# Earlier split of the second channel weights, a projection begun before the last transposes, and narrower padding memsets at the start of the channel phase

A Trainium2 kernel in raw Bass, reviewed for correctness before it was run.

## The reference

~~~python
import math
import jax, jax.numpy as jnp
from jax import lax
import numpy as np
D_MODEL = 1024
BATCH = 1
SEQ = 256
DEPTH = 1
DEC_BATCH = 1
DEC_SEQ = 1024
PAST_LEN = 128
A_HEADS = 8
A_HEAD_DIM = 64
A_WIDTH = A_HEADS * A_HEAD_DIM
A_CONV = 5
A_CHUNK = 64
B_GROUPS = ((128, 1), (512, 4), (2048, 16))
B_HEADS_PER_GROUP = 4
B_HEADS = B_HEADS_PER_GROUP * len(B_GROUPS)
B_HEAD_DIM = 64
B_WIDTH = B_HEADS * B_HEAD_DIM
B_OUT_WIDTH = B_HEADS_PER_GROUP * B_HEAD_DIM
B_BLOCK = 64
N_EXPERTS = 16
D_EXPERT = 1024
CAPACITY_FACTOR = 2
EPS = 1e-6
NEG = -1e30
SPLIT_POINTS = (3 * A_WIDTH,
                4 * A_WIDTH,
                4 * A_WIDTH + 2 * A_HEADS,
                4 * A_WIDTH + 4 * A_HEADS,
                4 * A_WIDTH + 4 * A_HEADS + 3 * B_WIDTH)
IN_WIDTH = 4 * A_WIDTH + 4 * A_HEADS + 3 * B_WIDTH + 2 * D_MODEL
kernel_name = "hybrid_deltanet_dilated_attn_ec_moe_encoder"
def rmsnorm(x, g):
    xf = x.astype(jnp.float32)
    y = xf * lax.rsqrt(jnp.mean(xf * xf, axis=-1, keepdims=True) + EPS)
    return (y * g.astype(jnp.float32)).astype(x.dtype)
def l2norm(x):
    xf = x.astype(jnp.float32)
    return xf * lax.rsqrt(jnp.sum(xf * xf, axis=-1, keepdims=True) + EPS)
def alibi_slopes():
    return jnp.asarray(2.0 ** (-8.0 * np.arange(1, B_HEADS + 1) / B_HEADS), dtype=jnp.float32)
def centred_depthwise_conv(x, w):
    c = x.shape[-1]
    pad = (A_CONV - 1) // 2
    return lax.conv_general_dilated(x, w.astype(x.dtype)[:, None, :], window_strides=(1,),
                                    padding=[(pad, pad)], dimension_numbers=('NWC', 'WIO', 'NWC'),
                                    feature_group_count=c)
def gated_delta_chunked(q, k, v, g, beta):
    bn, s, h, dk = q.shape
    dv = v.shape[-1]
    n = s // A_CHUNK
    f32 = jnp.float32
    def to_chunks(t):
        return t.astype(f32).reshape(bn, n, A_CHUNK, h, -1).transpose(1, 0, 3, 2, 4)
    qc = to_chunks(q) * (dk ** -0.5)
    kc, vc = to_chunks(k), to_chunks(v)
    gc = g.astype(f32).reshape(bn, n, A_CHUNK, h).transpose(1, 0, 3, 2)
    bc = beta.astype(f32).reshape(bn, n, A_CHUNK, h).transpose(1, 0, 3, 2)
    gcum = jnp.cumsum(gc, axis=-1)
    idx = jnp.arange(A_CHUNK)
    causal = idx[:, None] >= idx[None, :]
    strict = idx[:, None] > idx[None, :]
    decay = jnp.where(causal, jnp.exp(jnp.minimum(gcum[..., :, None] - gcum[..., None, :], 0.0)), 0.0)
    kb = kc * bc[..., None]
    lower = jnp.where(strict, jnp.einsum('nbhcd,nbhed->nbhce', kb, kc) * decay, 0.0)
    tmat = lower + jnp.eye(A_CHUNK, dtype=f32)
    rhs = jnp.concatenate([vc * bc[..., None], kb * jnp.exp(gcum)[..., None]], axis=-1)
    sol = lax.linalg.triangular_solve(tmat, rhs, left_side=True, lower=True, unit_diagonal=True)
    u, w = sol[..., :dv], sol[..., dv:]
    attn_intra = jnp.where(causal, jnp.einsum('nbhcd,nbhed->nbhce', qc, kc) * decay, 0.0)
    def step(state, inp):
        q_i, k_i, u_i, w_i, a_i, g_i = inp
        v_new = u_i - jnp.einsum('bhcd,bhdv->bhcv', w_i, state)
        o = (jnp.einsum('bhcd,bhdv->bhcv', q_i * jnp.exp(g_i)[..., None], state)
             + jnp.einsum('bhce,bhev->bhcv', a_i, v_new))
        g_last = g_i[..., -1]
        state = (state * jnp.exp(g_last)[..., None, None]
                 + jnp.einsum('bhcd,bhcv->bhdv', k_i * jnp.exp(g_last[..., None] - g_i)[..., None], v_new))
        return state, o
    state0 = jnp.zeros((bn, h, dk, dv), f32)
    _, o = lax.scan(step, state0, (qc, kc, u, w, attn_intra, gcum))
    return o.transpose(1, 0, 3, 2, 4).reshape(bn, s, h, dv)
def dilated_window_attention(q, k, v, window, dilation, slopes):
    bn, s, h, dh = q.shape
    side = window // (2 * dilation)
    length = s // dilation
    nb = -(-length // B_BLOCK)
    lp = nb * B_BLOCK
    bd = bn * dilation
    def to_phases(t):
        t = t.astype(jnp.float32).reshape(bn, length, dilation, h, dh).transpose(0, 2, 1, 3, 4)
        return jnp.pad(t.reshape(bd, length, h, dh), ((0, 0), (0, lp - length), (0, 0), (0, 0)))
    def neighbours(t):
        tb = jnp.pad(t, ((0, 0), (B_BLOCK, B_BLOCK), (0, 0), (0, 0))).reshape(bd, nb + 2, B_BLOCK, h, dh)
        return jnp.concatenate([tb[:, :-2], tb[:, 1:-1], tb[:, 2:]], axis=2)
    qb = to_phases(q).reshape(bd, nb, B_BLOCK, h, dh)
    kb = neighbours(to_phases(k))
    vb = neighbours(to_phases(v))
    qpos = jnp.arange(nb)[:, None] * B_BLOCK + jnp.arange(B_BLOCK)[None, :]
    kpos = (jnp.arange(nb)[:, None] - 1) * B_BLOCK + jnp.arange(3 * B_BLOCK)[None, :]
    delta = kpos[:, None, :] - qpos[:, :, None]
    valid = (jnp.abs(delta) <= side) & (kpos[:, None, :] >= 0) & (kpos[:, None, :] < length)
    dist = (jnp.abs(delta) * dilation).astype(jnp.float32)
    scores = (jnp.einsum('bnqhd,bnkhd->bhnqk', qb, kb) * (dh ** -0.5)
              - slopes[:, None, None, None] * dist)
    scores = jnp.where(valid, scores, NEG)
    lse = jax.nn.logsumexp(scores, axis=-1)
    p = jnp.exp(scores - lse[..., None])
    o = jnp.einsum('bhnqk,bnkhd->bnqhd', p, vb).reshape(bd, lp, h, dh)[:, :length]
    lse = lse.transpose(0, 2, 3, 1).reshape(bd, lp, h)[:, :length]
    o = o.reshape(bn, dilation, length, h, dh).transpose(0, 2, 1, 3, 4).reshape(bn, s, h, dh)
    lse = lse.reshape(bn, dilation, length, h).transpose(0, 2, 1, 3).reshape(bn, s, h)
    return o, lse
def token_mixer(hn, w_in, conv_w, a_log, dt_bias, a_norm, w_proj_a, w_proj_b, w_out):
    bn, s, _ = hn.shape
    dt = hn.dtype
    proj = jnp.einsum('bsd,dc->bsc', hn, w_in)
    qkv_a, z, beta_raw, alpha_raw, qkv_b, gates = jnp.split(proj, SPLIT_POINTS, axis=-1)
    qkv_a = jax.nn.silu(centred_depthwise_conv(qkv_a, conv_w))
    qa, ka, va = [t.reshape(bn, s, A_HEADS, A_HEAD_DIM) for t in jnp.split(qkv_a, 3, axis=-1)]
    qa, ka = l2norm(qa), l2norm(ka)
    beta = jax.nn.sigmoid(beta_raw.astype(jnp.float32)).reshape(bn, s, 2, A_HEADS)
    g = (-jnp.exp(a_log.astype(jnp.float32))
         * jax.nn.softplus(alpha_raw.astype(jnp.float32).reshape(bn, s, 2, A_HEADS) + dt_bias.astype(jnp.float32)))
    o_fwd = gated_delta_chunked(qa, ka, va, g[:, :, 0], beta[:, :, 0])
    flip = lambda t: jnp.flip(t, axis=1)
    o_bwd = flip(gated_delta_chunked(flip(qa), flip(ka), flip(va), flip(g[:, :, 1]), flip(beta[:, :, 1])))
    oa = rmsnorm(o_fwd + o_bwd, a_norm) * jax.nn.silu(z.astype(jnp.float32).reshape(bn, s, A_HEADS, A_HEAD_DIM))
    ya = jnp.einsum('bsc,cd->bsd', oa.reshape(bn, s, A_WIDTH).astype(dt), w_proj_a)
    qb, kb, vb = [t.reshape(bn, s, B_HEADS, B_HEAD_DIM) for t in jnp.split(qkv_b, 3, axis=-1)]
    slopes = alibi_slopes()
    outs, lses = [], []
    for gi, (window, dilation) in enumerate(B_GROUPS):
        hs = slice(gi * B_HEADS_PER_GROUP, (gi + 1) * B_HEADS_PER_GROUP)
        o_g, lse_g = dilated_window_attention(qb[:, :, hs], kb[:, :, hs], vb[:, :, hs], window, dilation, slopes[hs])
        outs.append(o_g)
        lses.append(lse_g)
    weights = jax.nn.softmax(jnp.stack(lses, axis=0), axis=0)
    ob = jnp.sum(weights[..., None] * jnp.stack(outs, axis=0), axis=0)
    yb = jnp.einsum('bsc,cd->bsd', ob.reshape(bn, s, B_OUT_WIDTH).astype(dt), w_proj_b)
    gate_a, gate_b = jnp.split(jax.nn.sigmoid(gates), 2, axis=-1)
    return jnp.einsum('bsd,de->bse', gate_a * ya + gate_b * yb, w_out)
def expert_choice_ffn(hn, w_router, w_gate, w_up, w_down):
    bn, s, d = hn.shape
    t = bn * s
    cap = (CAPACITY_FACTOR * t) // N_EXPERTS
    xt = hn.reshape(t, d)
    aff = jax.nn.softmax(jnp.einsum('td,de->te', xt, w_router).astype(jnp.float32), axis=-1)
    gate, idx = lax.top_k(aff.T, cap)
    xe = xt[idx]
    hdn = jax.nn.silu(jnp.einsum('ecd,edf->ecf', xe, w_gate)) * jnp.einsum('ecd,edf->ecf', xe, w_up)
    ye = jnp.einsum('ecf,efd->ecd', hdn, w_down) * gate[..., None].astype(hn.dtype)
    y = jnp.zeros_like(xt).at[idx.reshape(-1)].add(ye.reshape(-1, d))
    return y.reshape(bn, s, d)
def run_trunk(x, norm_mix, w_in, conv_w, a_log, dt_bias, a_norm, w_proj_a, w_proj_b, w_out,
              norm_ffn, w_router, w_gate, w_up, w_down, norm_final):
    for l in range(DEPTH):
        x = x + token_mixer(rmsnorm(x, norm_mix[l]), w_in[l], conv_w[l], a_log[l], dt_bias[l], a_norm[l],
                            w_proj_a[l], w_proj_b[l], w_out[l])
        x = x + expert_choice_ffn(rmsnorm(x, norm_ffn[l]), w_router[l], w_gate[l], w_up[l], w_down[l])
    return rmsnorm(x, norm_final)
def setup_inputs(seed: int = 0) -> dict:
    key = jax.random.key(seed)
    ks = jax.random.split(key, 20)
    f32 = jnp.float32
    nrm = lambda k, shape, scale: jax.random.normal(k, shape, f32) * scale
    dt0 = jnp.exp(jax.random.uniform(ks[6], (DEPTH, 2, A_HEADS), f32, math.log(1e-3), math.log(1e-1)))
    return {
        "x_prompt": nrm(ks[0], (BATCH, SEQ, D_MODEL), 1.0),
        "x_sample": nrm(ks[1], (DEC_BATCH, DEC_SEQ, D_MODEL), 1.0),
        "norm_mix": 1.0 + nrm(ks[2], (DEPTH, D_MODEL), 0.02),
        "w_in": nrm(ks[3], (DEPTH, D_MODEL, IN_WIDTH), D_MODEL ** -0.5),
        "conv_w": nrm(ks[4], (DEPTH, A_CONV, 3 * A_WIDTH), A_CONV ** -0.5),
        "a_log": jnp.log(jax.random.uniform(ks[5], (DEPTH, 2, A_HEADS), f32, 1.0, 16.0)),
        "dt_bias": dt0 + jnp.log(-jnp.expm1(-dt0)),
        "a_norm": 1.0 + nrm(ks[7], (DEPTH, A_HEAD_DIM), 0.02),
        "w_proj_a": nrm(ks[8], (DEPTH, A_WIDTH, D_MODEL), A_WIDTH ** -0.5),
        "w_proj_b": nrm(ks[9], (DEPTH, B_OUT_WIDTH, D_MODEL), B_OUT_WIDTH ** -0.5),
        "w_out": nrm(ks[10], (DEPTH, D_MODEL, D_MODEL), D_MODEL ** -0.5),
        "norm_ffn": 1.0 + nrm(ks[11], (DEPTH, D_MODEL), 0.02),
        "w_router": nrm(ks[12], (DEPTH, D_MODEL, N_EXPERTS), D_MODEL ** -0.5),
        "w_gate": nrm(ks[13], (DEPTH, N_EXPERTS, D_MODEL, D_EXPERT), D_MODEL ** -0.5),
        "w_up": nrm(ks[14], (DEPTH, N_EXPERTS, D_MODEL, D_EXPERT), D_MODEL ** -0.5),
        "w_down": nrm(ks[15], (DEPTH, N_EXPERTS, D_EXPERT, D_MODEL), D_EXPERT ** -0.5),
        "norm_final": 1.0 + nrm(ks[16], (D_MODEL,), 0.02),
    }
def reference(x_prompt, x_sample, norm_mix, w_in, conv_w, a_log, dt_bias, a_norm, w_proj_a, w_proj_b,
              w_out, norm_ffn, w_router, w_gate, w_up, w_down, norm_final):
    y_prompt = run_trunk(x_prompt, norm_mix, w_in, conv_w, a_log, dt_bias, a_norm, w_proj_a, w_proj_b, w_out,
                         norm_ffn, w_router, w_gate, w_up, w_down, norm_final)
    y_sample = run_trunk(x_sample, norm_mix, w_in, conv_w, a_log, dt_bias, a_norm, w_proj_a, w_proj_b, w_out,
                         norm_ffn, w_router, w_gate, w_up, w_down, norm_final)
    return (y_prompt, y_sample)
_drawn_inputs = setup_inputs
def setup_inputs(seed=0):
    import zlib
    import numpy as np
    out = dict(_drawn_inputs(seed))
    spreads = {}
    factors = {'norm_mix': 2.969, 'a_norm': 4.656, 'norm_ffn': 3.375, 'norm_final': 2.861}
    for name, (base, spread) in spreads.items():
        noise = np.random.default_rng([zlib.crc32(name.encode()), seed]).standard_normal(out[name].shape)
        drawn = base * np.exp(spread * noise) if base else spread * noise
        out[name] = __import__('jax').numpy.asarray(drawn.astype(out[name].dtype))
    for name, factor in factors.items():
        out[name] = (out[name] * factor).astype(out[name].dtype)
    return out
~~~

## The kernel before

This version passed the check below.

Parts that the change does not touch are left out, as marked.

~~~python
from contextlib import ExitStack, contextmanager
from dataclasses import dataclass
import numpy as np
import concourse.bass as bass
from concourse import mybir
ALU = mybir.AluOpType
ACT = mybir.ActivationFunctionType
F32 = mybir.dt.float32
U32 = mybir.dt.uint32
AX = mybir.AxisListType
P = 128
D = 1024
KT = D // P
TS, TP = 1024, 256
T = TS + TP
NT = T // P
CHUNKS = ((0, 512), (512, 512), (1024, 256))
CONV = 5
RAW = T + 6
EPS = 1e-6
A_TILES = 12
TOK_COLS = 3360
TOK_BLOCK = 336
TOK_BLOCKS = TOK_COLS // TOK_BLOCK
@contextmanager
def signals(nc):
    held = []
    def signal(name):
        held.append(nc.alloc_semaphore(name))
# ... lines 30 to 33 left out
HEADS, HD = 8, 64
CH = 64
STEPS = T // CH
S_STEPS = TS // CH
# ... lines 38 to 45 left out
F32R = mybir.dt.float32r
def rest(dve, out, whole, rounded):
    return dve.tensor_tensor(out, whole, rounded.bitcast(F32), ALU.subtract)
def multiply_split(pe, out, stationary, moving, first, last):
    pairs = ((0, 0), (0, 1), (1, 0))
# ... lines 51 to 54 left out
class ChannelWeights:
    whole: object
    rounded: object
    rest: object
    loaded: list
    rounded_done: object
    split_done: object
    wide: object
    proj_done: object
LN_AND_EXP = "natural_log_exp_and_others"
CHUNK_TILES = 4
def channel_weights(nc, ctx):
    sb = lambda n, d: ctx.enter_context(nc.sbuf_tensor(n, [P, 2, KT, P], d))
    sem = nc.alloc_semaphore
    return ChannelWeights(sb("ch_w", F32), sb("ch_w_rounded", F32R), sb("ch_w_rest", F32R), [sem(f"ch_w_ready{b}") for b in range(2)], sem("ch_w_rounded"), sem("ch_w_split"),
                          ctx.enter_context(nc.psum_tensor("ch_wide", [P, 2, 2, 512], F32)), sem("ch_proj_done"))
def project_rows(pe, out, weights, b, moving, ks):
    for k in ks:
        mm = multiply_split(pe, out, (weights.rounded[:, b, k, :], weights.rest[:, b, k, :]), (moving[0][:, k], moving[1][:, k]), k == 0, k == KT - 1)
    return mm
def phase_norm(nc, io, nT, nT_lo, ident, weights, spare):
    with ExitStack() as ctx:
        sb = lambda n, s, d=F32: ctx.enter_context(nc.sbuf_tensor(n, s, d))
        ps = lambda n, s: ctx.enter_context(nc.psum_tensor(n, s, F32))
        sem = ctx.enter_context(signals(nc))
        SPARE_TILES = 3
# ... lines 81 to 89 left out
        GROUPED = [(0,), (1,), *((t, t + 1) for t in range(2, NT, 2))]
# ... lines 91 to 100 left out
        xt_done = sem("p1_xt")
        rounded = sem("p1_rounded")
        rest_done = sem("p1_rest_done")
        with nc.Block() as block:
            @block.sync
            def _(sp):
                def load_weights(c):
                    sp.dma_start(weights.whole[:, c], io["w_ch"][c]).then_inc(weights.loaded[c], 16)
                for t in range(NT):
                    sp.dma_start(x_tile(t), io["x"][t * P:(t + 1) * P]).then_inc(x_in[t], 16)
                    if t == 0:
                        sp.dma_start(gain[:], io["norm_mix"].partition_broadcast(P)).then_inc(const_in, 16)
                        sp.dma_start(ident[:], io["ident"]).then_inc(const_in, 16)
                    if t == 2:
                        load_weights(0)
                load_weights(1)
            @block.gpsimd
            def _(pool):
                pool.memset(root_in[:], 1.0).then_inc(root_ready, 1)
            @block.scalar
            def _(act):
                def square(t):
                    act.wait_ge(x_in[t], 16)
                    if t:
                        act.wait_ge(sumsq, t)
                    act.activation(sq[:], x_tile(t), ACT.Square, accum_out=ss[:, 0, t:t + 1]).then_inc(sumsq, 1)
# ... lines 127 to 129 left out
                def round_tile(t):
                    for h in range(2):
                        act.wait_ge(xt_done, 2 * t + h + 1)
                        act.copy(nT[:, 4 * h:4 * h + 4, bass.ds(t * P, P)], px[:, t % 2, h, :].rearrange("p (k t) -> p k t", k=4)).then_inc(rounded, 1)
                act.wait_ge(root_ready, 1)
                act.activation(root_in[:], root_in[:], ACT.Sqrt).then_inc(root_loaded, 1)
# ... lines 136 to 138 left out
                root(1)
                for t in range(2, NT):
                    square(t)
                    if t >= 3:
                        round_tile(t - 3)
                        if t % 2 == 1:
                            root(group_of[t])
                    if t == 4:
                        act.wait_ge(weights.loaded[0], 16)
                        act.copy(weights.rounded[:, 0], weights.whole[:, 0]).then_inc(weights.rounded_done, 1)
                for t in range(NT - 3, NT):
                    round_tile(t)
                act.wait_ge(root_loaded, 1)
            @block.vector
            def _(dve):
                def inverse(g):
                    dve.wait_ge(sumsq, GROUPED[g][-1] + 1)
                    dve.tensor_scalar(ss[:, 1, group(g)], ss[:, 0, group(g)], 1.0 / D, EPS, ALU.mult, ALU.add).then_inc(mean_done, 1)
                    dve.wait_ge(mean_done, g + 1)
                    dve.reciprocal(ss[:, 1, group(g)], ss[:, 1, group(g)]).then_inc(inv_done, 1)
                def normalise(t):
                    dve.wait_ge(rstd_done, group_of[t] + 1)
                    if t >= 2:
                        dve.wait_ge(xt_done, 2 * (t - 2) + 2)
                    dve.scalar_tensor_tensor(out=xn[:, t % 2, :], in0=x_tile(t), scalar=ss[:, 2, t:t + 1], in1=gain[:], op0=ALU.mult, op1=ALU.mult).then_inc(xn_done, 1)
                def split(t):
                    for h in range(2):
                        here = lambda a: a[:, 4 * h:4 * h + 4, bass.ds(t * P, P)]
                        dve.wait_ge(rounded, 2 * t + h + 1)
                        rest(dve, here(nT_lo), px[:, t % 2, h, :].rearrange("p (k t) -> p k t", k=4), here(nT)).then_inc(rest_done, 1)
                inverse(0)
                dve.wait_ge(const_in, 32)
                normalise(0)
                inverse(1)
                normalise(1)
                for t in range(NT):
                    if t % 2 == 0 and t + 2 < NT:
                        inverse(group_of[t + 2])
                    split(t)
                    if t + 2 < NT:
                        normalise(t + 2)
                    if t == 2:
                        dve.wait_ge(weights.rounded_done, 1)
                        rest(dve, weights.rest[:, 0], weights.whole[:, 0], weights.rounded[:, 0]).then_inc(weights.split_done, 1)
            @block.tensor
            def _(pe):
                def first_rows(j, ks):
                    cols = slice(512 * j, 512 * j + 512)
                    mm = project_rows(pe, weights.wide[:, 0, j], weights, 0, (nT[:, :, cols], nT_lo[:, :, cols]), ks)
                    if ks[-1] == KT - 1:
                        mm.then_inc(weights.proj_done, 1)
                pe.wait_ge(const_in, 32)
                for t in range(NT):
                    pe.wait_ge(xn_done, t + 1)
                    for h in range(2):
                        if t >= 2:
                            pe.wait_ge(rest_done, 2 * t + h - 3)
                        for k in range(4):
                            mm = pe.transpose(px[:, t % 2, h, k * P:(k + 1) * P], xn[:, t % 2, (4 * h + k) * P:(4 * h + k + 1) * P], ident[:])
                        mm.then_inc(xt_done, 1)
                    if t == CHUNK_TILES:
                        pe.wait_ge(weights.split_done, 1)
                        pe.wait_ge(rest_done, 2 * CHUNK_TILES)
                    if CHUNK_TILES <= t < 2 * CHUNK_TILES:
                        first_rows(0, range(2 * (t - CHUNK_TILES), 2 * (t - CHUNK_TILES) + 2))
                pe.wait_ge(rest_done, 4 * CHUNK_TILES)
                first_rows(1, range(KT))
CH_TILES = 24
GAP = T + 2
PAD = 64
QK_COLS = PAD + TS + PAD + TP + PAD
GROUPS = (1, 4, 16)
def phase_channels(nc, io, dr, nT, nT_lo, ident, weights, tokens):
    with ExitStack() as ctx:
        sb = lambda n, s, d=F32: ctx.enter_context(nc.sbuf_tensor(n, s, d))
        ps = lambda n, s: ctx.enter_context(nc.psum_tensor(n, s, F32))
        sem = ctx.enter_context(signals(nc))
        wbuf, w_hi, w_lo = weights.whole, weights.rounded, weights.rest
        taps = sb("ch_taps", [P, A_TILES, CONV])
        power = sb("ch_power", [P, A_TILES])
        headsum = sb("ch_headsum", [P, P])
        raw = sb("ch_raw", [P, 2, RAW])
        conv = sb("ch_conv", [P, GAP])
        act_out = sb("ch_act", [P, 2, GAP])
        sq = sb("ch_sq", [P, GAP])
        rn = sb("ch_rn", [P, GAP])
        kn = sb("ch_kn", [P, 2, GAP])
        tok = sb("ch_tok", [P, 2, NT, P])
        perm = tokens.stage.rearrange("p t c -> p (t c)")[:, 0:2 * QK_COLS].rearrange("p (b c) -> p b c", b=2)
        eps = sb("ch_eps", [P, 1])
        wide = weights.wide
        tail = ps("ch_tail", [P, 512])
        aux = ps("ch_aux", [P, 3, 512])
        w_ready, w_rounded, w_split = weights.loaded, weights.rounded_done, weights.split_done
        const_ready = sem("ch_const_ready")
        pads_ready = sem("ch_pads_ready")
        proj_done = weights.proj_done
        raw_done = sem("ch_raw_done")
        conv_step = sem("ch_conv_step")
# ... lines 238 to 248 left out
        KN_STORES = 4
        def region(b, j):
            return wide[:, b, j, :] if j < 2 else tail[:, 0:CHUNKS[2][1]]
        with nc.Block() as block:
            @block.sync
            def _(sp):
# ... lines 255 to 268 left out
                with sp.Fori(1, A_TILES // 2 + 1) as i:
                    for b in range(2):
                        load(2 * i + b, b)
                        store(2 * i + b - 2, b)
                with sp.Fori(A_TILES // 2 + 1, CH_TILES // 2) as i:
                    for b in range(2):
                        load(2 * i + b, b)
                sp.dma_start(tokens.whole[:], io["w_tok"][0]).then_inc(tokens.loaded, 16)
                for b in range(2):
                    sp.wait_ge(kn_out[b], KN_STORES * 16 * A_TILES // 2)
            @block.gpsimd
            def _(pool):
                pool.memset(raw[:], 0.0).then_inc(pads_ready, 1)
                pool.memset(rn[:], 0.0).then_inc(pads_ready, 1)
                pool.memset(eps[:], EPS).then_inc(pads_ready, 1)
                pool.memset(perm[:], 0.0).then_inc(pads_ready, 1)
                def store(c, b, i):
                    pool.wait_ge(tok_done, 3 * c + 3)
                    pool.dma_start(dr["qkv_tok"][:, bass.ds(c * P, P)].rearrange("(t p) c -> p t c", p=P), tok[:, b]).then_inc(tok_out[b], 16)
                walk(pool, A_TILES, 0, store)
                def store_permuted(c, b):
                    pool.wait_ge(raw_done, 3 * c + 3)
                    pool.dma_start(dr["qk_att"][bass.ds((c - A_TILES) * P, P), :], perm[:, b]).then_inc(perm_out[b], 16)
                with pool.Fori(A_TILES // 2, CH_TILES // 2 - 1) as i:
                    for b in range(2):
                        store_permuted(2 * i + b, b)
                store_permuted(CH_TILES - 2, 0)
                rows = dr["qk_att"][(CH_TILES - 1 - A_TILES) * P:]
                for done, cols in ((2, slice(0, PAD + TS)), (3, slice(PAD + TS, QK_COLS))):
                    pool.wait_ge(raw_done, 3 * (CH_TILES - 1) + done)
                    pool.dma_start(rows[:, cols], perm[:, 1, cols]).then_inc(tokens.rows_stored, 16)
                for b in range(2):
                    pool.wait_ge(tok_out[b], 16 * A_TILES // 2)
                    pool.wait_ge(perm_out[b], 16 * ((CH_TILES - A_TILES) // 2 - b))
            @block.tensor
            def _(pe):
                def project(c, b, i, j):
# ... lines 306 to 311 left out
                    at, n = CHUNKS[j]
                    project_rows(pe, region(b, j)[:, 0:n], weights, b, (nT[:, :, at:at + n], nT_lo[:, :, at:at + n]), range(KT)).then_inc(proj_done, 1)
                def to_tokens(c, b):
                    pe.wait_ge(kn_done, c + 1)
# ... lines 316 to 342 left out
                tile(1, 1, 0)
                walk(pe, A_TILES, 2, lambda c, b, i: None if isinstance(c, int) else tile(c, b, i))
                tile(A_TILES, 0, A_TILES // 2)
                tile(A_TILES + 1, 1, A_TILES // 2)
                with pe.Fori(A_TILES // 2 + 1, CH_TILES // 2) as i:
                    for b in range(2):
                        for j in range(3):
                            project(2 * i + b, b, i, j)
                pe.wait_ge(tok_done, 3 * A_TILES)
                keep_busy(pe, aux[:, 0, 0:P], ident, 12)
            @block.scalar
            def _(act):
                act.wait_ge(pads_ready, 4)
                act.wait_ge(const_ready, 48)
                def evacuate(c, b, j):
                    act.wait_ge(proj_done, 3 * c + j + 1)
                    if j == 0 and not early(c, 2):
                        act.wait_ge(conv_step, CONV * (c - 1))
                    at, n = CHUNKS[j]
                    at += 2 + (2 if j == 2 else 0)
                    act.copy(raw[:, b, at:at + n], region(b, j)[:, 0:n]).then_inc(raw_done, 1)
                def tokens_out(c, b, i):
                    if not early(c, 2):
                        act.wait_ge(tok_out[b], 16 * i)
                    for j, (lo, hi) in enumerate(((0, 4), (4, 8), (8, NT))):
                        act.wait_ge(tr_done, 3 * c + j + 1)
                        act.copy(tok[:, b, lo:hi, :], aux[:, j, 0:(hi - lo) * P].rearrange("p (t c) -> p t c", c=P)).then_inc(tok_done, 1)
                def inverse_norm(c):
                    act.preload_act_table_set(LN_AND_EXP)
                    act.wait_ge(ss_done, c + 1)
                    if not early(c, 1):
                        act.wait_ge(kn_done, c)
                    act.activation(rn[:, 0:TS], aux[:, 0:2, :], ACT.Ln, bias=eps[:]).then_inc(ln_done, 1)
                    act.activation(rn[:, TS + 2:], aux[:, 2, 0:TP], ACT.Ln, bias=eps[:]).then_inc(ln_done, 1)
                    act.wait_ge(ln_done, 2 * c + 2)
                    act.activation(rn[:], rn[:], ACT.Exp, scale=power[:, bass.ds(c, 1)]).then_inc(rn_done, 1)
                def silu(c, b):
                    act.wait_ge(conv_step, CONV * (c + 1))
# ... lines 381 to 398 left out
                def permute(c, b, dilation, j):
# ... lines 400 to 403 left out
                    length = (TS if j < 2 else TP) // dilation
                    base = PAD if j < 2 else 2 * PAD + TS
                    first = at // dilation if j < 2 else 0
                    out = perm[:, b, base:base + length * dilation].rearrange("p (f t) -> p f t", f=dilation)[:, :, first:first + n // dilation]
                    act.copy(out, region(b, j)[:, 0:n].rearrange("p (t f) -> p f t", f=dilation)).then_inc(raw_done, 1)
                c = A_TILES
                for j in range(3):
# ... lines 411 to 425 left out
            def _(dve):
                def split(c, b, i):
                    dve.wait_ge(w_ready[b], 16 * (i + 1))
                    if not early(c, 2):
                        dve.wait_ge(proj_done, 3 * c - 3)
                    dve.tensor_copy(w_hi[:, b], wbuf[:, b]).then_inc(w_rounded, 1)
                    dve.wait_ge(w_rounded, c + 1)
                    rest(dve, w_lo[:, b], wbuf[:, b], w_hi[:, b]).then_inc(w_split, 1)
                def normalise(c, b, i):
                    dve.wait_ge(rn_done, c + 1)
                    if not early(c, 2):
                        dve.wait_ge(tr_done, 3 * c - 3)
                        dve.wait_ge(kn_out[b], KN_STORES * 16 * i)
                    dve.tensor_tensor(kn[:, b], act_out[:, b], rn[:], ALU.mult).then_inc(kn_done, 1)
                def convolve(c, b, taps_now):
                    if taps_now[0] == 0:
# ... lines 442 to 444 left out
                    for j in taps_now:
                        tap = taps[:, bass.ds(c, 1), j:j + 1].rearrange("p a b -> p (a b)")
                        if j == 0:
                            dve.tensor_scalar(conv[:], raw[:, b, 0:GAP], tap, None, ALU.mult).then_inc(conv_step, 1)
                        else:
                            dve.wait_ge(conv_step, CONV * c + j)
                            dve.scalar_tensor_tensor(out=conv[:], in0=raw[:, b, j:j + GAP], scalar=tap, in1=conv[:],
                                                     op0=ALU.mult, op1=ALU.add).then_inc(conv_step, 1)
                def tile(c, b, i):
                    if not early(c, 1):
                        split(c + 1, 1 - b, i + b)
                    convolve(c, b, range(2))
                    if not early(c, 1):
                        normalise(c - 1, 1 - b, i - (1 - b))
                    convolve(c, b, range(2, CONV))
                split(1, 1, 0)
                dve.wait_ge(const_ready, 48)
                walk(dve, A_TILES, 4, tile)
                split(A_TILES + 1, 1, A_TILES // 2)
                normalise(A_TILES - 1, 1, A_TILES // 2 - 1)
                with dve.Fori(A_TILES // 2 + 1, CH_TILES // 2) as i:
                    for b in range(2):
                        split(2 * i + b, b, i)
                dve.wait_ge(tokens.loaded, 16)
                dve.tensor_copy(tokens.rounded[:], tokens.whole[:]).then_inc(tokens.rounded_done, 1)
                dve.wait_ge(tokens.rounded_done, 1)
                rest(dve, tokens.rest[:], tokens.whole[:], tokens.rounded[:]).then_inc(tokens.split_done, 1)
GH = 4
WIN = 2 * P
OUT_W = GH * HD + 2 * GH
V_ROWS = QK_COLS
UNIT_HEADS = [2 * (s % 2) + s // 2 for s in range(GH)]
LOADED_AHEAD = 3
UNITS = 3 * NT
MIXER_AT = (4, 5, 6)
BEGUN_AT = (7, 8)
ORDER = (*range(TS // P, NT), *range(TS // P))
V_RING = 5
V_BLOCKS = NT + 2
# ... lines 484 to 493 left out
def phase_attention(nc, io, dr, ident, spare, begun, load_mixer_first):
    with ExitStack() as ctx:
        sb = lambda n, s, d=F32: ctx.enter_context(nc.sbuf_tensor(n, s, d))
        ps = lambda n, s: ctx.enter_context(nc.psum_tensor(n, s, F32))
# ... lines 498 to 546 left out
        FIRST_TABLES = [bias_of(ORDER[0], g) for g in range(3)]
        OTHER_TABLES = []
# ... lines 549 to 552 left out
        with nc.Block() as block:
            @block.sync
            def _(sp):
                rows = dr["qk_att"].rearrange("(s g p) c -> p s g c", s=2, p=P)
                vrows = dr["v_att"].rearrange("g r c -> r g c")
                def load(t):
                    b, tile = t % LOADED_AHEAD, ORDER[t]
                    if t >= LOADED_AHEAD:
                        sp.wait_ge(weighed, 3 * (t - LOADED_AHEAD + 1))
                    q0 = P * tile + PAD + (PAD if tile >= TS // P else 0)
                    for g in range(3):
                        if t == 0:
                            n = FIRST_TABLES[g]
                            sp.dma_start(distance[:, n], io["att_distance"][n]).then_inc(distance_loaded[n], 16)
                        sp.dma_start(q[:, b, g], rows[:, 0, 2 * g:2 * g + 2, q0:q0 + P]).then_inc(qk_loaded[b][g], 16)
                        sp.dma_start(k[:, b, g], rows[:, 1, 2 * g:2 * g + 2, q0 - PAD:q0 - PAD + WIN]).then_inc(qk_loaded[b][g], 16)
                    for h, m in enumerate(v_blocks(t)):
                        if t == 0 or m > v_blocks(t - 1)[1]:
                            sp.dma_start(v[:, m % V_RING], vrows[q0 - PAD + h * P:q0 - PAD + h * P + P]).then_inc(v_loaded[m % V_RING], 16)
                def load_tables(t):
                    for n in OTHER_TABLES:
# ... lines 574 to 616 left out
            def _(pe):
# ... lines 618 to 636 left out
                def weigh(u):
# ... lines 638 to 647 left out
                    for slot, h in enumerate(UNIT_HEADS):
                        for half in range(2):
                            for queries in (slice(0, PAD), slice(PAD, P)):
                                mm = pe.matmul(values[queries, u % 2, h * HD:(h + 1) * HD], pt[:, u % 2, half, slot, queries], v[:, blocks[half] % V_RING, g, h * HD:(h + 1) * HD],
                                               start=(half == 0), stop=(half == 1))
# ... lines 653 to 665 left out
            def _(act):
                def rows_out(u):
                    t, g = u // 3, u % 3
                    act.wait_ge(weighed, u + 1)
                    act.copy(stage[:, t % LOADED_AHEAD, g, 0:GH * HD], values[:, u % 2, 0:GH * HD]).then_inc(row_done, 1)
                def turned_out(u):
                    act.wait_ge(turned_done, u + 1)
                    if u >= 2:
                        act.wait_ge(weighed, u - 1)
                    act.copy(pt[:, u % 2, 0], turned[:, 0]).then_inc(pt_act, 1)
                def exponentials(u):
                    t, g = u // 3, u % 3
# ... lines 678 to 731 left out
BIASES = 8
PICKED = ((0, 0), (1, 0), (TS // P - 1, 0), (0, 1), (1, 1), (0, 2), (TS // P, 1), (TS // P, 2))
SLOPES = [float(x) for x in (2.0 ** (-8.0 * np.arange(1, 13) / 12)).astype(np.float32)]
def slope_of(n, slot):
    return SLOPES[PICKED[n][1] * GH + UNIT_HEADS[slot]]
def attention_distances():
    qi = np.arange(P)[:, None]
    delta = np.arange(WIN)[None, :] - PAD - qi
    out = []
    for t, g in PICKED:
# ... lines 742 to 749 left out
BLK = 32
FAR = (slice(0, BLK), slice(P - BLK, P))
NEAR = (slice(BLK, 2 * BLK), slice(2 * BLK, 3 * BLK))
NH = HEADS
# ... lines 754 to 757 left out
BETA_AT, ALPHA_AT, V_AT, Z_AT, GATE_AT = 0, 16, 32, 800, 1312
COLS = 5 * HEADS
GROUP_COUNT = TOK_BLOCKS * NT
VALUES_BEFORE = 3
def step_at(s):
    return 21 + 15 * s // 4
class TokenWeights:
    def __init__(self, nc, ctx):
        sb = lambda n, s, d=F32: ctx.enter_context(nc.sbuf_tensor(n, s, d))
        self.whole = sb("tk_w", [P, KT, TOK_BLOCK])
        self.rounded = sb("tk_w_rounded_first", [P, KT, TOK_BLOCK], F32R)
        self.rest = sb("tk_w_rest_first", [P, KT, TOK_BLOCK], F32R)
        self.stage = sb("tk_stage_second", [P, NT, TOK_BLOCK])
        self.loaded = nc.alloc_semaphore("tk_w_ready")
        self.rounded_done = nc.alloc_semaphore("tk_w_first_rounded")
        self.split_done = nc.alloc_semaphore("tk_w_first_split")
        self.rows_stored = nc.alloc_semaphore("ch_rows_stored")
def phase_tokens(nc, io, dr, nT, nT_lo, ident, tokens):
    with ExitStack() as ctx:
        sb = lambda n, s, d=F32: ctx.enter_context(nc.sbuf_tensor(n, s, d))
        ps = lambda n, s: ctx.enter_context(nc.psum_tensor(n, s, F32))
        sem = ctx.enter_context(signals(nc))
        BANKS = 4
        PARTS = 4
        wbuf, w_ready = tokens.whole, tokens.loaded
        w_hi = (tokens.rounded, sb("tk_w_rounded", [P, KT, TOK_BLOCK], F32R))
        w_lo = (tokens.rest, sb("tk_w_rest", [P, KT, TOK_BLOCK], F32R))
# ... lines 785 to 791 left out
        DCOLS_AT = 4 * NT * 2 * HEADS
        PACKED_AT = DCOLS_AT + NT * 2 * COLS
        TRI_AT = PACKED_AT + NT * 32
# ... lines 795 to 848 left out
        LAQ_STORES = 5
        SLOTS_N = range(GROUP_COUNT + 4)
        part_of = lambda part: slice(part * KT // PARTS, (part + 1) * KT // PARTS)
        with nc.Block() as block:
# ... lines 853 to 930 left out
            def _(pool):
                pool.memset(zero, 0.0).then_inc(zeroed, 1)
                pool.wait_ge(zeroed, 1)
                for r in (0, PAD + TS, 2 * PAD + TS + TP):
                    pool.dma_start(dr["v_att"][:, r:r + PAD, :].rearrange("g p c -> p g c"), zero).then_inc(pads_built, 16)
                def build_values():
                    pool.wait_ge(stored[0], 32)
# ... lines 938 to 1018 left out
            def _(act):
                def copy_out(n):
# ... lines 1021 to 1026 left out
                    if t == 0 and c == 2:
                        act.wait_ge(v_step, 3)
                    act.copy(stage[c % 2][:, t, :], acc[:, n % BANKS, 0:TOK_BLOCK]).then_inc(copied[0], 1)
                def growth(s):
                    b = s % 2
# ... lines 1032 to 1078 left out
            def _(dve):
                def split(c, part):
                    ks = part_of(part)
                    if part == 0:
# ... lines 1083 to 1086 left out
                    dve.wait_ge(w_rounded, PARTS * (c - 1) + part + 1)
                    rest(dve, w_lo[c % 2][:, ks], wbuf[:, ks], w_hi[c % 2][:, ks]).then_inc(w_split, 1)
                def copy_out(n):
                    c, t = n // NT, n % NT
# ... lines 1091 to 1190 left out
BATCH = 4
TOKEN_BATCHES = 3
BATCH_STRIDE = 5
LATE_GROUPS = STEPS // BATCH - TOKEN_BATCHES
BLOCK = BLK * BLK
TERMS = (BLK // 2) * (BLK // 2)
PART_ROWS = (0, 8, 15, 22, BLK - 1)
# ... lines 1198 to 1250 left out
RING = 4
# ... lines 1252 to 1259 left out
LOADED_EARLY = 2
LOADS = 10
DELTA_SHAPES = dict(at=[P, NH, CH], kq=[P, NH, 2 * CH], off=[P, NH, BLK], x0=[P, NH, BLK], x1=[P, NH, BLK], kv=[P, 2, NH, HD])
# ... lines 1263 to 1282 left out
class EarlyLoads:
# ... lines 1284 to 1293 left out
    CONSTANTS = 16 * 4
# ... lines 1295 to 1304 left out
def early_loads(nc, ctx):
    sb = lambda n, shape: ctx.enter_context(nc.sbuf_tensor(n, shape, F32))
# ... lines 1307 to 1309 left out
    return EarlyLoads(**of, cols=cols, spread=spread, const_in=nc.alloc_semaphore("dl_const_in"), loaded=[nc.alloc_semaphore(f"dl_loaded{b}") for b in range(LOADED_EARLY)])
AHEAD_STEPS = RING - 1
MIXER_STEPS = (4, 7, 10, 13)
FIRST_TILE_STEP = STEPS - 3
def phase_delta(nc, io, dr, ident, begun, load_mixer, first_tile):
    with ExitStack() as ctx:
        sb = lambda n, s, d=F32: ctx.enter_context(nc.sbuf_tensor(n, s, d))
        ps = lambda n, s: ctx.enter_context(nc.psum_tensor(n, s, F32))
# ... lines 1318 to 1345 left out
        with nc.Block() as block:
# ... lines 1347 to 1493 left out
            def _(act):
                def step(s, b, i, prompt):
                    act.wait_ge(v_done, s + 1)
                    act.copy(paired(vb[:]), vbank).then_inc(v_out, 1)
                    if isinstance(s, int) and s == STEPS - 2:
                        first_tile.activate(act)
# ... lines 1500 to 1502 left out
                    for d in range(2):
                        half = slice(HD * (1 - d), HD * (1 - d) + HD)
                        act.copy(ostage[half, b % 2], uobank[half, b % 2, d]).then_inc(o_out, 1)
                    act.wait_ge(o_out, 2 * s + 2)
                    if not (isinstance(s, int) and s + AHEAD_STEPS >= STEPS):
# ... lines 1508 to 1569 left out
EXPERTS = 16
CAP_S, CAP_P = 2 * TS // EXPERTS, 2 * TP // EXPERTS
SLOTS = CAP_S + CAP_P
HALF = 512
MIXER_WEIGHTS = len(MIXER_AT) + len(MIXER_STEPS)
def shared_weights(nc, ctx, io):
    held = ctx.enter_context(nc.sbuf_tensor("weights", [P, HELD, KT, PIECE], F32))
    wide = [held[:, n:n + 2].rearrange("p s k c -> p (s k c)").rearrange("p (k c) -> p k c", c=D) for n in range(0, HELD, 2)]
    mixer = wide[0], wide[1][:, 0:2], wide[2:]
    mixer_ready = nc.alloc_semaphore("mixer_weights_ready")
    mixer_rest_ready = nc.alloc_semaphore("mixer_rest_ready")
    w_loaded = [nc.alloc_semaphore(f"expert_weights_{n}_loaded") for n in range(HELD)]
# ... lines 1582 to 1593 left out
GANG = 4
GANGS = EXPERTS // GANG
QUARTERS = P // CAP_P
QUARTER = D // QUARTERS
class FirstTile:
    def __init__(self, nc, ctx, held):
        sb = lambda n, s: ctx.enter_context(nc.sbuf_tensor(n, s, F32))
# ... lines 1601 to 1614 left out
        self.loaded, self.eps_set, self.summed, self.squared, self.mean, self.dm, self.silu, self.ln, self.rstd, self.exp, self.gate_done, self.on_done, self.weighted_done = (
            nc.alloc_semaphore(f"ft_{n}") for n in names)
    LOADS = 6
# ... lines 1618 to 1682 left out
LAST = 5
ROUNDS = CAP_S // 8
PROMPT_ROUNDS = CAP_P // 8
LOW_TILES = 5
LOW_W, HIGH_W = LOW_TILES * P, TS - LOW_TILES * P
ROWS_H, ROWS_P = slice(0, EXPERTS), slice(32, 32 + EXPERTS)
LOW_AT_ONCE = {9: (0, 0, 1, 2), 10: (1, 1, 2, 3)}
LAST_SAMPLE = TS // P - 1
class Routing:
    def __init__(self, nc, ctx):
        sb = lambda n, s, d=F32: ctx.enter_context(nc.sbuf_tensor(n, s, d))
# ... lines 1694 to 1698 left out
def phase_merge(nc, io, dr, ident, weights, weights_ready, rest_ready, load_rest, load_ahead, first_tile, routing):
    with ExitStack() as ctx:
        sb = lambda n, s, d=F32: ctx.enter_context(nc.sbuf_tensor(n, s, d))
        ps = lambda n, s: ctx.enter_context(nc.psum_tensor(n, s, F32))
# ... lines 1703 to 1749 left out
        S = {n: sem(f"mg_{n}") for n in (
# ... lines 1751 to 1760 left out
        with nc.Block() as block:
# ... lines 1762 to 1965 left out
            def _(act):
# ... lines 1967 to 1972 left out
                def mix_out(t):
                    act.wait_ge(S["mix_turned"], t + 1)
                    act.copy(mixes_t(t)[:], wide_turned[:]).then_inc(S["mix_t"], 1)
                def open_gates(t):
                    act.wait_ge(gates_in[t % 3], 16 * (t // 3 + 1))
                    act.activation(gates[:, t % 3], gates[:, t % 3], ACT.Sigmoid).then_inc(S["sig"], 1)
                def turned_out(t):
                    act.wait_ge(S["on_turned"], t + 1)
                    if t >= 2:
                        act.wait_ge(S["y_done"], 4 * (t - 1))
                    act.copy(mixin_t[:, t % 2], in_turned[:, 0:6, :]).then_inc(S["on_t"], 1)
                last_sample = NT + 2
                turned_out(0)
                first_tile.open_gates(act)
                for c in range(1, NT + LAST):
# ... lines 1988 to 2019 left out
                    if has(c - 4):
                        act.wait_ge(S["hn_turned"], c - 3)
                        act.copy(hn_t[:], wide_turned[:]).then_inc(S["hn_t"], 1)
                    if c == last_sample - 1:
                        exponentials(c - 4)
# ... lines 2025 to 2234 left out
MERGE_STEPS = 6
BUSY_NORMED, BUSY_COPY, BUSY_TURNED, BUSY_RANKS, BUSY_GATHER, BUSY_ROUNDED = 16, 4, 4, 16, 12, 8
DE = 1024
FT = DE // P
PIECE = 2 * P
NP = 3 * KT // 2
WIDE = 1024
HALVES = 2
HALF_TILES = FT // HALVES
HELD = 8
SPLIT = 5
AHEAD = 3
PLACES = 10
LAST_E = EXPERTS - 1
FINAL_SLOTS = NT // 2
FINAL_FIRST = 2
FINAL_SQUARES = {6: (0, 1), 7: (2, 3), 10: (4, 5), 11: (6, 7, 8, 9)}
def phase_experts(nc, io, dr, ident, held, w_loaded, routing, y):
    with ExitStack() as ctx:
        sb = lambda n, s, d=F32: ctx.enter_context(nc.sbuf_tensor(n, s, d))
        ps = lambda n, s: ctx.enter_context(nc.psum_tensor(n, s, F32))
# ... lines 2256 to 2307 left out
        H = NT // FINAL_SLOTS
        def opens(e):
            return e % GANG == GANG - 1 and e + 1 < EXPERTS
        with nc.Block() as block:
# ... lines 2312 to 2465 left out
            def _(act):
                def round_weights(i):
# ... lines 2468 to 2470 left out
                    if i >= SPLIT:
                        act.wait_ge(s_done, i - SPLIT + 1)
                    act.copy(w_hi[:, i % SPLIT], raw(i)).then_inc(w_rounded, 1)
                def round_x(e):
                    act.wait_ge(x_turned, e + 1)
                    act.copy(xt[:, :, 0], flat(x_turned_to).rearrange("p (k n) -> p k n", k=KT)).then_inc(xt_hi, 1)
                def take_prompt(g):
                    act.wait_ge(xp_turned, g + 1)
                    act.copy(xpt[:, g % 2, 0:4], y_acc[:, 0].rearrange("p (k n) -> p k n", k=4)).then_inc(xpt_low, 1)
                def silu(e, f):
                    act.wait_ge(s_done, at(e, HALF_TILES * (f + 1)))
# ... lines 2482 to 2487 left out
                def round_hidden(e, f):
                    act.wait_ge(h_turned, 2 * e + f + 1)
                    act.copy(ht[:, 4 * f:4 * f + 4, 0], turned_to(f)[:, 0:512].rearrange("p (k n) -> p k n", k=4)).then_inc(ht_hi, 1)
                    act.wait_ge(hp_turned, 2 * e + f + 1)
                    act.copy(hpt[:, 4 * f:4 * f + 4], turned_to(f)[:, 512:512 + P].rearrange("p (k n) -> p k n", k=4)).then_inc(hpt_out, 1)
                def rows_out(e):
                    act.wait_ge(s_done, at(e, NP))
# ... lines 2495 to 2548 left out
            def _(dve):
                def split_weights(i):
                    if i >= NP * EXPERTS:
                        return
                    dve.wait_ge(w_rounded, i + 1)
                    rest(dve, w_lo[:, i % SPLIT], raw(i), w_hi[:, i % SPLIT]).then_inc(w_split, 1)
                def rest_x(e):
                    dve.wait_ge(xt_hi, e + 1)
                    rest(dve, xt[:, :, 1], flat(x_turned_to).rearrange("p (k n) -> p k n", k=KT), xt[:, :, 0]).then_inc(xt_lo, 1)
                def take_prompt(g):
                    dve.wait_ge(xp_turned, g + 1)
# ... lines 2560 to 2569 left out
                def rest_hidden(e, f):
                    dve.wait_ge(ht_hi, 2 * e + f + 1)
                    rest(dve, ht[:, 4 * f:4 * f + 4, 1], turned_to(f)[:, 0:512].rearrange("p (k n) -> p k n", k=4), ht[:, 4 * f:4 * f + 4, 0]).then_inc(ht_lo, 1)
                def final_inverse(k):
                    cols = slice(H * k, H * k + H)
# ... lines 2575 to 2630 left out
def layer(nc, io, y):
    dram = lambda n, s, d=F32: nc.dram_tensor(n, s, d, kind="Internal").ap()
# ... lines 2633 to 2640 left out
    with nc.sbuf_tensor("identity", [P, P], F32) as ident:
        with nc.sbuf_tensor("normed", [P, KT, T], F32R) as normed, nc.sbuf_tensor("normed_rest", [P, KT, T], F32R) as normed_lo:
# ... lines 2643 to 2692 left out
def kernel(**inputs):
# ... lines 2694 to 2697 left out
    io = {n[3:]: nc.dram_tensor(n, a.shape, mybir.dt.from_np(a.dtype), kind="ExternalInput").ap() for n, a in arrays.items()}
    y = nc.dram_tensor("y", [T, D], F32, kind="ExternalOutput").ap()
# ... lines 2700 to 2703 left out
~~~

## The change

The change shortens the hand-off from the norm phase to the channel phase. The second channel-weight tile is rounded on ScalarE and split on VectorE at the end of the norm phase. TensorE starts the second 512-column projection on three of its eight k-tiles before it transposes the last token tile. In the channel phase, GpSimd zeroes only the padding columns of `raw`, `rn` and `perm` instead of the whole buffers, so that ScalarE can begin evacuating sooner.

~~~diff
--- before.py
+++ after.py
@@ -110,9 +110,9 @@
                     sp.dma_start(x_tile(t), io["x"][t * P:(t + 1) * P]).then_inc(x_in[t], 16)
                     if t == 0:
                         sp.dma_start(gain[:], io["norm_mix"].partition_broadcast(P)).then_inc(const_in, 16)
                         sp.dma_start(ident[:], io["ident"]).then_inc(const_in, 16)
-                    if t == 2:
+                    if t == 3:
                         load_weights(0)
                 load_weights(1)
             @block.gpsimd
             def _(pool):
@@ -147,8 +147,10 @@
                         act.wait_ge(weights.loaded[0], 16)
                         act.copy(weights.rounded[:, 0], weights.whole[:, 0]).then_inc(weights.rounded_done, 1)
                 for t in range(NT - 3, NT):
                     round_tile(t)
+                act.wait_ge(weights.loaded[1], 16)
+                act.copy(weights.rounded[:, 1], weights.whole[:, 1]).then_inc(weights.rounded_done, 1)
                 act.wait_ge(root_loaded, 1)
             @block.vector
             def _(dve):
                 def inverse(g):
@@ -179,17 +181,23 @@
                         normalise(t + 2)
                     if t == 2:
                         dve.wait_ge(weights.rounded_done, 1)
                         rest(dve, weights.rest[:, 0], weights.whole[:, 0], weights.rounded[:, 0]).then_inc(weights.split_done, 1)
+                dve.wait_ge(weights.rounded_done, 2)
+                rest(dve, weights.rest[:, 1], weights.whole[:, 1], weights.rounded[:, 1]).then_inc(weights.split_done, 1)
             @block.tensor
             def _(pe):
                 def first_rows(j, ks):
                     cols = slice(512 * j, 512 * j + 512)
                     mm = project_rows(pe, weights.wide[:, 0, j], weights, 0, (nT[:, :, cols], nT_lo[:, :, cols]), ks)
                     if ks[-1] == KT - 1:
                         mm.then_inc(weights.proj_done, 1)
                 pe.wait_ge(const_in, 32)
+                AHEAD = 3
                 for t in range(NT):
+                    if t == NT - 1:
+                        pe.wait_ge(rest_done, 4 * CHUNK_TILES)
+                        first_rows(1, range(AHEAD))
                     pe.wait_ge(xn_done, t + 1)
                     for h in range(2):
                         if t >= 2:
                             pe.wait_ge(rest_done, 2 * t + h - 3)
@@ -200,10 +208,9 @@
                         pe.wait_ge(weights.split_done, 1)
                         pe.wait_ge(rest_done, 2 * CHUNK_TILES)
                     if CHUNK_TILES <= t < 2 * CHUNK_TILES:
                         first_rows(0, range(2 * (t - CHUNK_TILES), 2 * (t - CHUNK_TILES) + 2))
-                pe.wait_ge(rest_done, 4 * CHUNK_TILES)
-                first_rows(1, range(KT))
+                first_rows(1, range(AHEAD, KT))
 CH_TILES = 24
 GAP = T + 2
 PAD = 64
 QK_COLS = PAD + TS + PAD + TP + PAD
@@ -277,12 +284,14 @@
                 for b in range(2):
                     sp.wait_ge(kn_out[b], KN_STORES * 16 * A_TILES // 2)
             @block.gpsimd
             def _(pool):
-                pool.memset(raw[:], 0.0).then_inc(pads_ready, 1)
-                pool.memset(rn[:], 0.0).then_inc(pads_ready, 1)
+                for at in (0, TS + 2):
+                    pool.memset(raw[:, :, at:at + 2], 0.0).then_inc(pads_ready, 1)
                 pool.memset(eps[:], EPS).then_inc(pads_ready, 1)
-                pool.memset(perm[:], 0.0).then_inc(pads_ready, 1)
+                pool.memset(rn[:, TS:TS + 2], 0.0).then_inc(pads_ready, 1)
+                for at in (0, PAD + TS, QK_COLS - PAD):
+                    pool.memset(perm[:, :, at:at + PAD], 0.0).then_inc(pads_ready, 1)
                 def store(c, b, i):
                     pool.wait_ge(tok_done, 3 * c + 3)
                     pool.dma_start(dr["qkv_tok"][:, bass.ds(c * P, P)].rearrange("(t p) c -> p t c", p=P), tok[:, b]).then_inc(tok_out[b], 16)
                 walk(pool, A_TILES, 0, store)
@@ -351,9 +360,9 @@
                 pe.wait_ge(tok_done, 3 * A_TILES)
                 keep_busy(pe, aux[:, 0, 0:P], ident, 12)
             @block.scalar
             def _(act):
-                act.wait_ge(pads_ready, 4)
+                act.wait_ge(pads_ready, 7)
                 act.wait_ge(const_ready, 48)
                 def evacuate(c, b, j):
                     act.wait_ge(proj_done, 3 * c + j + 1)
                     if j == 0 and not early(c, 2):
@@ -456,9 +465,8 @@
                     convolve(c, b, range(2))
                     if not early(c, 1):
                         normalise(c - 1, 1 - b, i - (1 - b))
                     convolve(c, b, range(2, CONV))
-                split(1, 1, 0)
                 dve.wait_ge(const_ready, 48)
                 walk(dve, A_TILES, 4, tile)
                 split(A_TILES + 1, 1, A_TILES // 2)
                 normalise(A_TILES - 1, 1, A_TILES // 2 - 1)
~~~

## The check

The check is the build for the chip, then a run in the instruction-level simulator with its race detector on. The run must end, and the outputs must be finite and agree with the reference within bounds. The ways it can end:

A. it passes
B. a data race: two accesses to the same memory (SBUF, PSUM or DRAM) that nothing orders, a PSUM bank conflict among them
C. a semaphore race: a wait that different increments can meet, or an increment or clear that is not ordered with a wait and can change what the wait sees
D. deadlock or hang: instructions wait on each other for ever, whether the build finds the cycle, the simulator stops, or the run times out
E. NaN or inf turns up in an output or on the way
F. wrong values: finite, but they differ from the reference by more than the check allows
G. a read of memory that was never written or still holds another tile's data, or an access out of bounds
H. the build refuses the kernel: no space, an operand or instruction that the hardware rules do not allow, or a check of the builder such as low-precision accumulation
I. the chip stops the program with an error

## The review, before the run

**Padding of `raw` (highest risk).** The full memset is gone, so every column that is read needs another writer.
- `RAW = T + 6` = 1286, with `TS` = 1024 and `TP` = 256.
- `evacuate` adds 2 to `at`, and 2 more for `j == 2`. It writes 2..513, 514..1025 and 1028..1283.
- The memsets `for at in (0, TS + 2)` write 0..1 and 1026..1027.
- Columns 1284 and 1285 of both buffers have no writer left.

They are read. `convolve` takes `raw[:, b, j:j + GAP]` with `GAP` = 1282, so j = 3 ends at column 1284 and j = 4 at column 1285. Output column 1281 is prompt token 255 and needs 1284 and 1285 for taps 3 and 4. Column 1280 (token 254) needs 1284 for tap 4. These two columns are the right-hand zero padding of the prompt sequence, and the old whole-buffer memset supplied it. This place deserves the least trust.

**What those bytes hold.** `raw` is allocated after the norm phase's `ExitStack` closes. If allocation is stack-like, about 200 floats (`taps`, `power`, `headsum`) precede it. The two tails then sit near float offsets 1484 and 2770 of the area that the norm phase used. That phase kept several 4 KiB-per-partition buffers there (x tiles, `gain`, `sq`, `xn`), all written. Stale finite numbers of order one to three are therefore likeliest; bytes never written would be NaN.

With finite data, q, k and v of the last two prompt tokens are wrong in all 12 convolved tiles. The taps have a scale of about 0.45 and raw projections about 3, so the error is roughly a fifth of a typical value. The backward delta scan starts from those tokens, so its state carries the error to earlier ones. `a_norm` is scaled by 4.656, and router choices may flip. That should exceed a bound which a split-fp32r kernel is built to meet.

**Other padding.**
- `perm`: `QK_COLS` = 1472. The pads at 0, 1088 and 1408, 64 wide each, complement the data at 64..1087 and 1152..1407. Safe.
- `rn`: the two `Ln` writes cover 0..1023 and 1026..1281, and the memset covers 1024..1025 before the full-width `Exp`. Safe.
- `pads_ready`: 2 + 1 + 1 + 3 = 7, matching `act.wait_ge(pads_ready, 7)`. VectorE reads `raw` behind ScalarE's evacuation, so the pads are ordered.

**Weights 1.**
- `weights.whole[:, 1]` is filled by `load_weights(1)`; ScalarE waits `weights.loaded[1]` at 16.
- `rounded_done` reaches 2, VectorE waits for 2, and `split_done` reaches 2.
- These are the values that the removed `split(1, 1, 0)` left. The next one, `split(2, ...)`, waits `w_rounded` at 3.
- The earlier waits for 1 can be met only by the first increment, since each semaphore has one in-order producer in this phase.

**Early projection.**
- Before tile 9, TensorE waits `rest_done` at 16, which is tiles 0 to 7 with two increments each. Their transposes were already issued.
- `split(7)` needs `round_tile(7)`, which waits `xt_done` at 16. Neither needs TensorE's tile 9, so there is no cycle.
- k-tiles 0..2 then 3..7 leave one accumulation group open in `wide[:, 0, 1]` while the transposes use `px`, a separate tensor in other banks.
- Only the second call ends at `KT - 1`, so `proj_done` still ends at 2.
- The weight operand is buffer 0, disjoint from the buffer 1 now being split.

**Load order.** Moving `load_weights(0)` from after x tile 2 to after tile 3 only delays it. ScalarE still waits for `loaded[0]`, and nothing upstream depends on that copy.

**Numerics and operand rules.** A ScalarE copy to fp32r replaces a VectorE copy, as weight tile 0 already did. The small GpSimd memsets target SBUF only. Neither is a concern.

Chances: A 5%, B 3%, C 2%, D 2%, E 14%, F 54%, G 18%, H 1%, I 1%.
Forecast: F

## The result

The version read memory that it had not written, or went out of bounds.

~~~text
RuntimeError: Attempt to read data for sbuf tensor ch_raw (id: 25) accessed memory that's potentially conflicting with
  - xall (line 77, 
~~~

## The repair

A later version passed the same check. Against the failing version:

~~~diff
--- before.py
+++ after.py
@@ -279,19 +279,19 @@
                         store(2 * i + b - 2, b)
                 with sp.Fori(A_TILES // 2 + 1, CH_TILES // 2) as i:
                     for b in range(2):
                         load(2 * i + b, b)
                 sp.dma_start(tokens.whole[:], io["w_tok"][0]).then_inc(tokens.loaded, 16)
                 for b in range(2):
                     sp.wait_ge(kn_out[b], KN_STORES * 16 * A_TILES // 2)
             @block.gpsimd
             def _(pool):
-                for at in (0, TS + 2):
+                for at in (0, TS + 2, RAW - 2):
                     pool.memset(raw[:, :, at:at + 2], 0.0).then_inc(pads_ready, 1)
                 pool.memset(eps[:], EPS).then_inc(pads_ready, 1)
                 pool.memset(rn[:, TS:TS + 2], 0.0).then_inc(pads_ready, 1)
                 for at in (0, PAD + TS, QK_COLS - PAD):
                     pool.memset(perm[:, :, at:at + PAD], 0.0).then_inc(pads_ready, 1)
                 def store(c, b, i):
                     pool.wait_ge(tok_done, 3 * c + 3)
                     pool.dma_start(dr["qkv_tok"][:, bass.ds(c * P, P)].rearrange("(t p) c -> p t c", p=P), tok[:, b]).then_inc(tok_out[b], 16)
                 walk(pool, A_TILES, 0, store)
@@ -355,19 +355,19 @@
                 tile(A_TILES + 1, 1, A_TILES // 2)
                 with pe.Fori(A_TILES // 2 + 1, CH_TILES // 2) as i:
                     for b in range(2):
                         for j in range(3):
                             project(2 * i + b, b, i, j)
                 pe.wait_ge(tok_done, 3 * A_TILES)
                 keep_busy(pe, aux[:, 0, 0:P], ident, 12)
             @block.scalar
             def _(act):
-                act.wait_ge(pads_ready, 7)
+                act.wait_ge(pads_ready, 8)
                 act.wait_ge(const_ready, 48)
                 def evacuate(c, b, j):
                     act.wait_ge(proj_done, 3 * c + j + 1)
                     if j == 0 and not early(c, 2):
                         act.wait_ge(conv_step, CONV * (c - 1))
                     at, n = CHUNKS[j]
                     at += 2 + (2 if j == 2 else 0)
                     act.copy(raw[:, b, at:at + n], region(b, j)[:, 0:n]).then_inc(raw_done, 1)
                 def tokens_out(c, b, i):
~~~

## Which parts matter

Each of these was run through the same check:

- only the part of the repair at lines 288 to 288 (from `for at in (0, TS + 2):`) of the failing version: failed with a data race ("RaceCondition: Single-core race (core 0) / READ(tk_stage_second) without proper synchronization with prior op WRITE(tk_stage_second) which is Pool instruction #13, but this READ is only synchronized with Pool instructions through #12. The current op is SDMA packets on SWDGE queue 0 (qPoolDynamic) engines 0,1,2,3,4,5,6,7,8,9,10,11,12,13,14,15 (#12 on engine 0). / Prior Instruction I-567 :  PL Memset out=[dt.float32@tk_stage_second_set+1408:[[3360, 128], [1472, 2], [1, 64]]] mode=Const constant=0  update:S[ch_pads_ready]++1")
- only the part of the repair at lines 364 to 364 (from `act.wait_ge(pads_ready, 7)`) of the failing version: deadlocked ("DeadlockException: Deadlock detected! / simulate(): machine quiescent with 45 timeline(s) still parked — deadlock: /   core 0 I-1350: parked on SemWait { wait: SyncWait { sync_type: semaphore, id: 110, ant_name: Some("ch_pads_ready"), wait_mode: sem_ge_imm, wait_value: Some(8), wait_reg: None }, receive_overhead_ns: 4 }")

## Why

**The fault.** The change replaced `pool.memset(raw[:], 0.0)` by `for at in (0, TS + 2): pool.memset(raw[:, :, at:at + 2], 0.0)`. The whole-buffer memset had also written the last two columns of `raw`. After the change nothing shown writes them.

The arithmetic uses `RAW = T + 6` = 1286 and `GAP = T + 2` = 1282. ScalarE's `evacuate` writes columns 2..513, 514..1025 and 1028..1283. The two memsets write 0..1 and 1026..1027. Columns 1284 and 1285 of both buffers are left over.

`convolve` reads `raw[:, b, j:j + GAP]`. For j = 2 the read ends at column 1283, which is written. For j = 3 it ends at 1284 and for j = 4 at 1285. These columns are the right-hand zero padding of the prompt sequence.

**How the message comes about.** `ch_raw` is allocated in `phase_channels`, after the `ExitStack` of `phase_norm` has freed its buffers. The simulator refuses most reads of bytes that still belong to an earlier tile. The message names `ch_raw` as the tensor read and `xall`, from line 77, as the conflicting one. Counting back from the marker for lines 81 to 89, line 77 is the `sb` helper of `phase_norm`. So the unwritten bytes of `raw` still counted as a norm-phase buffer's, and the read was refused.

**Which repair lines matter.** Both do, in different ways.
- `for at in (0, TS + 2, RAW - 2):` zeroes columns 1284 and 1285. Run alone, it removed the `ch_raw` error and exposed a race. There are now eight memsets (3 + 1 + 1 + 3), but ScalarE still waited for 7. The unordered write is the memset at offset 1408, `QK_COLS - PAD`, the last `perm` pad. The reader is a DMA on the Pool queue. The Pool stores of `perm` wait on `raw_done`, so their knowledge of the pads comes through ScalarE's wait, which covered only seven.
- `act.wait_ge(pads_ready, 8)` restores that cover. Run alone, it deadlocked. The seven memsets stand first in Pool's stream and give seven increments. The wait for 8 stands first in ScalarE's stream, and no increment remains to meet it.

The first line cures the fault: it restores the zeros that the convolution needs. The second cures no error of the failing version, where 7 was the right count; it is needed because the first adds an increment.

**What has nothing to do with it.** The early split of weight buffer 1, the removed `split(1, 1, 0)`, the projection begun before the last transposes, the later `load_weights(0)` and the narrowed `rn` and `perm` memsets all stay in the version that passed.

**Not settled.** The message is cut after the first conflicting tensor and does not name the reading instruction. By the code shown, the tap j = 3 of a convolution is the first read to reach column 1284. How far the outputs would have been off with stale data was not run.

## On a chip

It would do harm: taps 3 and 4 would multiply whatever the norm phase left in those two columns, so the convolved q, k and v of the last two prompt tokens would be wrong, and the backward scan starts from those tokens. This rests on the code: the reads stay inside `raw`'s own row, and the Trainium skill's page "SBUF — State Buffer" describes no check by the chip on which tensor last wrote the bytes, so nothing suggests that the chip would object. It was not run on a chip.

## The review in hindsight

The review found the exact cause: columns 1284 and 1285 lost their only writer, and taps 3 and 4 read them. It then chose F at 54% and gave G 18%.

The step that went wrong is "Stale finite numbers of order one to three are therefore likeliest; bytes never written would be NaN." It assumed that a read of left-over bytes either returns finite data or returns NaN. The simulator has a third answer: it refuses most reads of bytes that still belong to an earlier tile.

The review's own placement of the two tails inside the norm phase's x tiles, `gain`, `sq` and `xn` was the evidence for G. The message names a norm-phase tensor, `xall`. Most reads of bytes with an earlier owner and no writer under the new one stop the run, before any output can be compared.

Its conclusions on the other parts of the change agree with the repair; its estimate of the size of the error was not tested. The count of seven increments against the wait was right, and the weight split and early projection were left unchanged in the version that passed.

## What to carry to other kernels

When a whole-buffer memset is narrowed to the padding, list every column interval written by the remaining writers and compare their union with the whole column range of every read, the last tap of a convolution included. The far end of the last segment is a pad too. In this simulator, most reads of an unwritten column in reused SBUF are refused, so forecast that before wrong values. Each memset added or removed that increments a shared semaphore must change a wait meant to cover all of them by the same number: here a wait one too low gave a race and a wait one too high a deadlock.
